# A change to a kernel

A Trainium2 kernel in raw Bass. Each change is traced through the code before it is run; then its result is given, and at the end why.

## The inputs

From the reference program:

~~~python
D_MODEL = 1024
BATCH = 1
SEQ = 256
DEPTH = 2
D_MIX = D_MODEL
HG_HEADS = 4
HG_WIDTH = D_MIX // 4
HG_HEAD_DIM = HG_WIDTH // HG_HEADS
HG_KEY_DIM = 64
HG_CHUNK = 16
LRU_WIDTH = D_MIX // 4
LRU_BLOCKS = 4
LRU_BLOCK_DIM = LRU_WIDTH // LRU_BLOCKS
CONV_WIDTH = 4
LRU_C = 8.0
DA_WIDTH = D_MIX - HG_WIDTH - LRU_WIDTH
DA_HEADS = 4
DA_HEAD_DIM = DA_WIDTH // (2 * DA_HEADS)
Q_BLOCK = 128
D_FF = 3584
N_EXPERTS = 8
TOP_K = 2
N_DENSE = (DEPTH + 1) // 2
N_MOE = DEPTH // 2
DN_ALPHA = (2.0 * DEPTH) ** 0.25
DN_BETA = (8.0 * DEPTH) ** -0.25
EPS = 1e-5
PROJ_SIZES = (HG_HEADS * HG_KEY_DIM, HG_HEADS * HG_KEY_DIM, HG_WIDTH, HG_WIDTH,
              LRU_WIDTH, LRU_WIDTH, DA_WIDTH, DA_WIDTH, DA_WIDTH)
PROJ_SPLITS = tuple(sum(PROJ_SIZES[:i + 1]) for i in range(len(PROJ_SIZES) - 1))
D_PROJ = sum(PROJ_SIZES)
kernel_name = 'hybrid_hgrn2_rglru_diffattn_moe_deepnorm'
~~~

The reference program's inputs, by name, type and shape:

~~~text
x: float32 [1, 256, 1024]
w_in: float32 [2, 1024, 3072]
w_out: float32 [2, 1024, 1024]
hg_lb_logits: float32 [2, 256]
hg_norm_g: float32 [2, 256]
lru_conv_w: float32 [2, 4, 256]
lru_conv_b: float32 [2, 256]
lru_wa: float32 [2, 4, 64, 64]
lru_ba: float32 [2, 256]
lru_wx: float32 [2, 4, 64, 64]
lru_bx: float32 [2, 256]
lru_lambda: float32 [2, 256]
da_lq1: float32 [2, 64]
da_lk1: float32 [2, 64]
da_lq2: float32 [2, 64]
da_lk2: float32 [2, 64]
da_norm_g: float32 [2, 512]
ln1_g: float32 [2, 1024]
ln1_b: float32 [2, 1024]
ln2_g: float32 [2, 1024]
ln2_b: float32 [2, 1024]
ffn_wg: float32 [1, 1024, 3584]
ffn_wu: float32 [1, 1024, 3584]
ffn_wd: float32 [1, 3584, 1024]
router_w: float32 [1, 1024, 8]
moe_wg: float32 [1, 8, 1024, 3584]
moe_wu: float32 [1, 8, 1024, 3584]
moe_wd: float32 [1, 8, 3584, 1024]
~~~

## The kernel

This version passes the check below. Parts that the changes do not touch are left out, as marked.

~~~python
import math
from contextlib import ExitStack
import concourse.bass as bass
from concourse import mybir
P = 128
SLOT_RAW = 3
SLOT_SPLIT = 3
AHEAD = 3
PIECE = 2048
FAR = -3.0e38
def decoder_trunk(nc, x, w_in, w_out, hg_lb_logits, hg_norm_g, lru_conv_w, lru_conv_b, lru_wa, lru_ba,
                  lru_wx, lru_bx, lru_lambda, da_lq1, da_lk1, da_lq2, da_lk2, da_norm_g,
# ... lines 13 to 16 left out
    _, SEQ, D = x.shape
    DEPTH = w_in.shape[0]
    TB = SEQ // P
    DC = D // P
    NCOL = w_in.shape[2] // 256
    F = ffn_wg.shape[2]
    FB = F // 512
    E = moe_wg.shape[1]
    TOP_K = 2
    HALF = P // 2
    HEAVY, OVER = 3, 5
    COLS = E + OVER
# ... lines 29 to 38 left out
    N_MIX = NCOL + len(OUT_ORDER)
    N_FFN = 6 * FB
    MIX0 = [l * (N_MIX + N_FFN) for l in range(DEPTH)]
    DENSE0 = MIX0[0] + N_MIX
    MOE0 = MIX0[1] + N_MIX
    NB = FB // 2 + 1
    ITEM0 = MOE0 + 12
    SEAM0 = ITEM0 + N_FFN - 14
    RING, ONCE = 14, 5
# ... lines 48 to 52 left out
    with ctx:
        def sb(name, shape, dt=f32, where=ctx):
            return where.enter_context(nc.sbuf_tensor(name, shape, dt))
        def sem(name):
            return ctx.enter_context(nc.semaphore(name))
        with ExitStack() as places:
            ring_t = [sb(f"raw{k}", [P, PIECE], f32, places) for k in range(SLOT_RAW + AHEAD + SLOT_SPLIT + 2)]
# ... lines 60 to 63 left out
        with ExitStack() as places:
            once_t = [sb(f"once{k}", [P, PIECE], f32, places) for k in range(ONCE)]
# ... lines 66 to 70 left out
        xres = sb("xres", [P, TB, D])
        ident = sb("ident", [P, P])
        iota_row = sb("iota_row", [P, P])
        before = sb("before", [P, P], bf16)
# ... lines 75 to 81 left out
        iota_half = sb("iota_half", [P, P])
# ... lines 83 to 87 left out
        lam_sum = sb("lam_sum", [1, 2 * DEPTH])
        lam_one = sb("lam_one", [1, DEPTH])
        lam_neg = sb("lam_neg", [P, DEPTH])
        lb = sb("lb", [P, DEPTH, 2])
        lb_rest = sb("lb_rest", [P, DEPTH, 2])
        lb_tmp = sb("lb_tmp", [P, 8])
        decay = sb("decay", [P, 2 * DEPTH])
        decay_neg = sb("decay_neg", [P, 2 * DEPTH])
# ... lines 96 to 103 stand in the diff
        rstd = sb("rstd", [P, TB])
        with ExitStack() as mixer_only:
            def mb(name, shape, dt=f32):
# ... lines 107 to 146 left out
        hid2 = [hid[:, 0:512], hid1[:, :]]
        with ExitStack() as places:
            extra_t = [sb(f"extra{k}", [P, PIECE], f32, places) for k in range(3)]
# ... lines 150 to 156 stand in the diff
        best_f = sb("best_f", [P, TB, 8])
        hot = sb("hot", [P, TOP_K, TB, E])
        gates = sb("gates", [P, 4, TB])
        routed = sb("routed", [P, TB, E], bf16)
        combine = sb("combine", [P, TB, E])
        place = sb("place", [P, TB, E])
# ... lines 163 to 166 left out
        count_sb = sb("count_sb", [P, E])
# ... lines 168 to 175 left out
        slot_gate = sb("slot_gate", [P, TB, COLS])
        slot_at = sb("slot_at", [P, TB, COLS])
# ... lines 178 to 181 left out
        gate_tok = sb("gate_tok", [P, TB])
# ... lines 183 to 185 left out
        pick = hid1[:, 0:SEQ].rearrange("p (t n) -> p t n", t=TB)
# ... lines 187 to 192 left out
        bank = [ctx.enter_context(nc.psum_tensor(f"bank{k}", [P, 512], f32)) for k in range(8)]
        full = [sem(f"full{k}") for k in range(SLOT_RAW)]
        got = [sem(f"got{k}") for k in range(RING)]
        got_once = [sem(f"got_once{k}") for k in range(ONCE)]
        hi_ready, lo_ready, used = sem("hi_ready"), sem("lo_ready"), sem("used")
        x_in = [sem(f"x_in{t}") for t in range(TB)]
        vec_in, gate_in, lam_in, norm_in, rw_in, stored = [
            sem(n) for n in "vec_in gate_in lam_in norm_in rw_in stored".split()]
        consts, consts2, lam_taken, vecT_done, vec_done, lam_exp, lam_done, lamB_done, lx_blank = [
            sem(n) for n in "consts consts2 lam_taken vecT_done vec_done lam_exp lam_done lamB_done lx_blank".split()]
        early_done, x_ready, xT_done, xT_hi_ready, xT_lo_ready, norm_used = [
            sem(n) for n in "early_done x_ready xT_done xT_hi_ready xT_lo_ready norm_used".split()]
        taken, f_ready, logf_done, qk_ready, rel_done, exp_done, side_done, level_done, level_taken = [
            sem(n) for n in ("taken f_ready logf_done qk_ready rel_done exp_done side_done "
                             "level_done level_taken").split()]
        xc_ready, gates_done, act_lru, tanh_done, root_in, root_done, gelu_in, gelu_sig, lru_out, lru_hi = [
            sem(n) for n in ("xc_ready gates_done act_lru tanh_done root_in root_done gelu_in gelu_sig "
                             "lru_out lru_hi").split()]
        score_done, score_taken, max_done, prob_done, ratio_done, w_done, wT_done, wT_taken = [
            sem(n) for n in "score_done score_taken max_done prob_done ratio_done w_done wT_done wT_taken".split()]
        hpv_done, hsq_done, hms_done, hstd_done, hgate_done, hout_done, hT_done, hT_hi_ready, mix_lo = [
            sem(n) for n in "hpv_done hsq_done hms_done hstd_done hgate_done hout_done hT_done hT_hi_ready mix_lo".split()]
        dpv_done, dsq_done, dms_done, dstd_done, dout_done, dT_done, dT_hi_ready = [
# ... lines 216 to 223 stand in the diff
            sem(n) for n in ("m_pick m_pickT m_pick_out m_slot m_gath m_xg_tok m_xgT m_xg_hi m_xg_lo "
                             "m_back m_acc").split()]
        m_silu, m_h, m_T, m_T_hi, m_T_lo, m_y_full, m_y_half = [
            sem(n) for n in "m_silu m_h m_T m_T_hi m_T_lo m_y_full m_y_half".split()]
        dve_step, act_step, pool_step = sem("dve_step"), sem("act_step"), sem("pool_step")
        def ring(c, turns=0):
            return c % SLOT_RAW, c % SLOT_SPLIT, 16 * (c // SLOT_RAW + 1) + 16 * (TURN // SLOT_RAW) * turns, c + TURN * turns
        actT = [t[:, :].rearrange("p (c t) -> p c t", c=DC) for t in (actT_hi, actT_lo)]
        xg_hi, xg_lo = actT_lo[:, 0:DC * P], actT_lo[:, DC * P:2 * DC * P]
        hT_hi, hT_lo = mixT_lo[:, 0:8 * P], mixT_lo[:, 8 * P:16 * P]
        xg = [t.rearrange("p (c t) -> p c t", c=DC) for t in (xg_hi, xg_lo)]
        hT = [t.rearrange("p (c t) -> p c t", c=8) for t in (hT_hi, hT_lo)]
        places = [SLOT_RAW + k for k in range(AHEAD)] + [(MOE0 + k) % SLOT_RAW for k in range(SLOT_RAW)] + [
            SLOT_RAW + AHEAD + (MOE0 + k) % SLOT_SPLIT for k in range(SLOT_SPLIT)] + [
            SLOT_RAW + AHEAD + SLOT_SPLIT + 1, SLOT_RAW + AHEAD + SLOT_SPLIT]
        parts = part_t + w_lo + [actT_hi, mixT_hi]
        ring_w = [ring_t[k][:, :] for k in places]
# ... lines 241 to 248 stand in the diff
        def early(c, i):
            return isinstance(i, int) and i == 0 and c - MOE0 < RING
        def slot_of(c, i=None):
            return c - MOE0 if early(c, i) else (c - MOE0 - ONCE) % RING
        def landed_at(c, i):
            return 16 if early(c, i) else 16 * ((c - MOE0 - ONCE) // RING + 1) + 16 * (N_FFN // RING) * i
        SILU_AT = [SEAM0 + 4, ITEM0, ITEM0 + 12, ITEM0 + 22]
        HID_AT = [SEAM0 + 8, ITEM0 + 4, ITEM0 + 16, ITEM0 + 24]
        def at(p):
            return SEAM0 + p if p < 8 else SEAM0 + p + 2 if p < 12 else SEAM0 + p - 32 if p >= 40 else ITEM0 + p - 12
# ... lines 259 to 264 stand in the diff
            return (1, (2 * r, 2 * r + 1)) if r < 2 else (0, tuple(range(DA_HEADS)))
        in_v = w_in.rearrange("l (c p) (b n) -> l b p c n", p=P, n=256)
        out_v = w_out.rearrange("l (q c p) n -> l q p c n", p=P, c=2)
# ... lines 268 to 277 left out
        def _(sp):
            def load(c, src, turns=0, reuse=True):
                slot, _, _, n = ring(c, turns)
                if reuse:
                    sp.wait_ge(lo_ready, n - SLOT_RAW + 1)
                dst = raw[slot][:, :].rearrange("p (c n) -> p c n", c=src.shape[1])
                sp.dma_start(dst, src).then_inc(full[slot], 16)
            def load_vectors():
                rows = [(hg_lb_logits, C_LB, 4), (hg_norm_g, C_HGN, 4), (lru_conv_b, C_CB, 4), (lru_ba, C_BA, 4),
                        (lru_bx, C_BX, 4), (lru_lambda, C_LAM, 4), (da_norm_g, C_DAN, 8)]
                for v, at, n in rows:
                    sp.dma_start(vec_rows[at:at + n, :], v.rearrange("l (c p) -> (l c) p", p=P)).then_inc(vec_in, 16)
                sp.dma_start(vec_rows[C_CW:C_CW + 16, :],
                             lru_conv_w.rearrange("l j (c p) -> (l j c) p", p=P)).then_inc(vec_in, 16)
                for k, v in enumerate((da_lq1, da_lk1, da_lq2, da_lk2)):
                    sp.dma_start(lam_rows[:, k, :], v.rearrange("(a l) d -> a (l d)", a=1)).then_inc(lam_in, 16)
            def load_router():
                sp.dma_start(rw[:, :, :], router_w[0].rearrange("(c p) e -> p c e", p=P)).then_inc(rw_in, 16)
            def load_mixer(l):
                for j in range(NCOL):
                    load(MIX0[l] + j, in_v[l, ORDER[j]], reuse=MIX0[l] + j >= SLOT_RAW)
                    if l == 0 and j == 0:
                        for t in range(TB):
                            sp.dma_start(xres[:, t, :], x[0, t * P:(t + 1) * P, :]).then_inc(x_in[t], 16)
# ... lines 302 to 305 left out
                for j, q in enumerate(OUT_ORDER):
                    load(MIX0[l] + NCOL + j, out_v[l, q])
            def load_piece(c, i, src, flat=False, first=False):
                k = c - MOE0
                slot = slot_of(c, 0 if first else i)
                where, landed = ring_w[slot], got[slot]
                if not first or k >= 2 * RING + ONCE:
                    sp.wait_ge(used, c + N_FFN * i - RING + 1)
                elif k >= RING + ONCE:
# ... lines 315 to 324 stand in the diff
                    sp.wait_ge(mix_lo, 4 * DEPTH)
# ... lines 326 to 332 stand in the diff
                if b < NB - 1:
                    for q in pieces:
                        load_piece(c + q, i, moe_up_v[m][e, :, 2 * q:2 * q + 2, 1024 * b:1024 * b + 1024], first=first)
                else:
                    for q in range(2):
                        load_piece(c + q, i, moe_up_v[m][e, :, 4 * q:4 * q + 4, 1024 * b:1024 * b + 512], first=first)
            def load_down(c, e, b, i, first=False, pieces=range(4)):
                for d in pieces if b < NB - 1 else range(2):
# ... lines 341 to 350 stand in the diff
                load_up(ITEM0 + 8, 0, e, 2, i, first)
                load_up(ITEM0 + 12, 1, e, 2, i, first)
                load_down(ITEM0 + 16, e, 1, i, first)
                load_up(ITEM0 + 20, 0, e, 3, i, first)
                load_up(ITEM0 + 22, 1, e, 3, i, first)
                load_down(ITEM0 + 24, e, 2, i, first)
                if last:
                    load_down(SEAM0, e, 3, i)
            def load_seam(e, e_next, i):
                load_up(SEAM0, 0, e_next, 0, i)
                load_up(SEAM0 + 4, 1, e_next, 0, i)
                load_down(SEAM0 + 8, e, 3, i)
                load_up(SEAM0 + 10, 0, e_next, 1, i)
            load_mixer(0)
            with sp.Fori(0, FB) as fb:
                for h in range(2):
                    for m in range(2):
                        load(DENSE0 + 2 * h + m, up_v[m][2 * fb + h], fb)
                for h in range(2):
# ... lines 370 to 375 stand in the diff
            load_blocks(0, 0, False, True)
            sp.wait_ge(items_done, 1)
            n_first = sp.value_load(item_i[0:1, 0:1], min_val=1, max_val=1 + OVER)
            def expert(col):
                return sp.value_load(item_i[0:1, bass.ds(col + 1, 1)], min_val=0, max_val=E - 1)
            def next_item(col, next_col, i, last=False):
                e = expert(col)
# ... lines 383 to 393 left out
            for q in range(2 * TB):
                sp.wait_ge(x_ready, 2 * TB * (2 * DEPTH - 1) + q + 1)
                cols = slice(q % 2 * 512, (q % 2 + 1) * 512)
                sp.dma_start(out[0, q // 2 * P:(q // 2 + 1) * P, cols], xres[:, q // 2, cols]).then_inc(stored, 16)
            sp.wait_ge(stored, 16 * 2 * TB)
# ... lines 399 to 401 left out
            def step(ins):
                count[0] += 1
                ins.then_inc(pool_step, 1)
                pool.wait_ge(pool_step, count[0])
# ... lines 406 to 473 left out
        def _(pe):
            def product(o, a, b, first, last):
                pe.matmul(o, a[0], b[0], start=first, stop=False, skip_group_check=True)
                pe.matmul(o, a[1], b[0], start=False, stop=False, skip_group_check=True)
                return pe.matmul(o, a[0], b[1], start=False, stop=last, skip_group_check=True)
# ... lines 479 to 482 left out
            def keep_clock(k, times, width=512):
                for _ in range(times):
                    pe.matmul(bank[k][:, 0:width], zeros[:, :], keep[0][:, 0:width] if width > P else zeros[:, :],
                              start=True, stop=True)
            def add_zero(k, times):
                for _ in range(times):
                    pe.matmul(bank[k][:, :], zeros[:, :], keep[0][:, :], start=False, stop=False,
                              skip_group_check=True)
            def transpose_x(n):
                for q in range(2 * TB):
# ... lines 493 to 498 left out
                    else:
                        pe.wait_ge(x_ready, 2 * TB * (n - 1) + q + 1)
                    for c in range(4):
                        last = pe.transpose(bank[q][:, c * P:(c + 1) * P],
                                            xres[:, t, (4 * h + c) * P:(4 * h + c + 1) * P], ident[:, :])
                    last.then_inc(xT_done, 1)
# ... lines 505 to 510 stand in the diff
                    pe.wait_ge(taken, NCOL * l + j - 3)
                for g in range(2):
                    for c in range(DC):
                        if ORDER[j] in TOKEN_MAJOR:
                            a = [t[:, c, g * P:(g + 1) * P] for t in actT]
# ... lines 516 to 520 left out
                last.then_inc(used, 1)
# ... lines 522 to 558 left out
            def scores(l, r):
                if r == 0:
                    pe.wait_ge(taken, NCOL * l + 9)
# ... lines 562 to 581 left out
            def out_project(l, j, between=None):
# ... lines 583 to 588 left out
                last.then_inc(used, 1)
            def out_project_attention(l):
                for t in range(TB):
                    for j in (2, 3):
# ... lines 593 to 597 left out
                        if t == 1:
                            last.then_inc(used, 1)
# ... lines 600 to 618 left out
            for l in range(DEPTH):
# ... lines 620 to 622 left out
                for j in range(NCOL):
                    project(l, j)
                    if j == 0 and l == 0:
                        pe.wait_ge(vec_in, 16 * 8)
                        pe.transpose(bank[7][:, 0:N_VEC], vec_rows[:, :], ident[0:N_VEC, 0:N_VEC]).then_inc(vecT_done, 1)
# ... lines 628 to 642 left out
                pe.wait_ge(taken, NCOL * (l + 1))
# ... lines 644 to 672 left out
                for h in range(DA_HEADS):
                    for t in range(TB):
                        last = pe.transpose(bank[4 + h // 2][:, (h % 2) * SEQ + t * P:(h % 2) * SEQ + (t + 1) * P],
                                            dout[:, t, h * P:(h + 1) * P], ident[:, :])
                last.then_inc(dT_done, 1)
# ... lines 678 to 686 stand in the diff
                with pe.Fori(0, FB) as fb:
                    for k in range(4):
                        w = piece(DENSE0 + k, 256, fb)
                        for g in range(2):
                            for c in range(DC):
                                last = product(bank[k][:, g * SEQ:(g + 1) * SEQ],
                                               [t[:, c, g * P:(g + 1) * P] for t in w],
                                               [t[:, c, :] for t in actT], c == 0, c == DC - 1)
                        last.then_inc(used, 1)
                    for h in range(2):
                        w = piece(DENSE0 + 4 + h, D, fb)
                        pe.wait_ge(d_lo, 2 * fb + h + 1)
                        for t in range(TB):
                            for c in range(2):
                                for n in range(2):
                                    last = product(bank[4 + 2 * t + n][:, :],
                                                   [m[:, 2 * h + c, t * P:(t + 1) * P] for m in mixT],
                                                   [v[:, c, n * 512:(n + 1) * 512] for v in w], False, True)
# ... lines 705 to 720 stand in the diff
            pe.matmul(bank[4][:, E:2 * E], all_ones[:, :], routed[:, 0, :], start=False, stop=True)
# ... lines 722 to 728 stand in the diff
                return [t.rearrange("p (c n) -> p c n", n=width)
                        for t in (w_hi[k][:, :], ring_lo[slot_of(at(p))])]
            def whole_piece(c, width, i):
                k = once_of(c, i)
                if k is not None:
                    pe.wait_ge(got_once[k], 16)
                    return once_w[k].rearrange("p (c n) -> p c n", n=width)
                pe.wait_ge(got[slot_of(c, i)], landed_at(c, i))
                return ring_w[slot_of(c, i)].rearrange("p (c n) -> p c n", n=width)
            def up_full(f, p, m, wide=True):
                for q in range(4 if wide else 2):
# ... lines 740 to 745 left out
                    last.then_inc(used, 1)
            def up_half(c0, m, i, wide=True):
                width = 512 if wide else 256
                for q in range(4 if wide else 2):
                    w = whole_piece(c0 + q, 2 * width, i)
                    for k in range(2 if wide else 4):
                        c = 2 * q + k if wide else 4 * q + k
                        for r in range(2):
                            last = pe.matmul(bank[m][HALF * r:HALF * r + HALF, 0:width],
                                             xh[:, c % 4, HALF * (c // 4):HALF * (c // 4) + HALF],
                                             w[:, k, width * r:width * r + width], start=c == 0, stop=c == DC - 1,
                                             skip_group_check=True, tile_position=(0, HALF * r))
                    last.then_inc(used, 1)
# ... lines 759 to 768 left out
            def down_full(f, p, n, pieces=range(4), first=False):
                pe.wait_ge(m_T_lo, n)
                for d in pieces:
# ... lines 772 to 777 left out
                    last.then_inc(used, 1)
            def down_half(c, n, i, wide=True, first=False):
                pe.wait_ge(m_T_lo, n)
                for d in range(4 if wide else 2):
                    w = whole_piece(c + d, D, i)
                    r, j = (d // 2, d % 2) if wide else (d, 0)
                    for k in range(2):
                        for m in range(2):
                            last = pe.matmul(bank[4][HALF * m:HALF * m + HALF, :],
                                             hTh[:, 2 * j + k, HALF * r:HALF * r + HALF],
                                             w[:, k, m * 512:(m + 1) * 512],
                                             start=first and d + k == 0, stop=False, skip_group_check=True,
# ... lines 790 to 795 stand in the diff
                    last = pe.matmul(bank[3][:, SEQ:SEQ + 1], pick[:, t, :], gate_tok[:, t:t + 1],
                                     start=t == 0, stop=t == TB - 1)
                last.then_inc(m_pickT, 1)
            def gather_full(n):
                pe.wait_ge(m_pick, n)
                for h in range(2):
                    for t in range(TB):
                        last = pe.matmul(bank[6 + h][:, :], pick[:, t, :], xs[:, t, h * 512:(h + 1) * 512],
# ... lines 804 to 806 left out
            def gather_half(n):
                pe.wait_ge(m_pick, n)
                for t in range(TB):
                    for r in range(2):
                        last = pe.matmul(bank[6][HALF * r:HALF * r + HALF, :], pick[:, t, 0:HALF],
                                         xs[:, t, r * 512:(r + 1) * 512], start=t == 0, stop=t == TB - 1,
                                         skip_group_check=True, tile_position=(0, HALF * r))
# ... lines 814 to 955 left out
        def _(act):
            count = [0]
            def step(ins):
                count[0] += 1
                ins.then_inc(act_step, 1)
                act.wait_ge(act_step, count[0])
            def hi(c, turns=0):
                slot, k, landed, n = ring(c, turns)
                act.wait_ge(full[slot], landed)
                if c >= SLOT_SPLIT:
                    act.wait_ge(used, n - SLOT_SPLIT + 1)
                act.activation(w_hi[k][:, :], raw[slot][:, :], ACT.Copy).then_inc(hi_ready, 1)
            def xT_hi(n):
                for q in range(2 * TB):
                    act.wait_ge(xT_done, 2 * TB * n + q + 1)
                    act.activation(xT_part(0, q), bank[q][:, :].rearrange("p (c t) -> p c t", c=4),
                                   ACT.Copy).then_inc(xT_hi_ready, 1)
# ... lines 973 to 988 left out
            def take_weights(l, n):
                act.wait_ge(wT_done, 3 * l + n + 1)
                act.activation(pairT[:, :, (1, 2, 0)[n], :, :],
                               bank[(6, 7, 5)[n]][:, :].rearrange("p (g h t) -> p g h t", g=2, h=2),
                               ACT.Copy).then_inc(wT_taken, 1)
            for l in range(DEPTH):
# ... lines 995 to 999 left out
                for j in range(NCOL):
                    hi(MIX0[l] + j + 3)
                    act.wait_ge(used, MIX0[l] + j + 1)
# ... lines 1003 to 1070 left out
                    if j == 8:
                        act.wait_ge(lru_out, l + 1)
                        act.activation(mixT_hi[:, 2 * SEQ:4 * SEQ], lr[:, :], ACT.Copy).then_inc(lru_hi, 1)
# ... lines 1074 to 1082 stand in the diff
                last.then_inc(hsq_done, 1)
                act.wait_ge(hms_done, l + 1)
                act.activation(head_r[:, :], head_ms[:, :], ACT.Sqrt, bias=eps[:, :],
                               scale=1.0 / HG_DIM).then_inc(hstd_done, 1)
                hi(MIX0[l] + N_MIX - 1)
# ... lines 1088 to 1105 left out
                for h in range(DA_HEADS):
                    last = act.activation(mixT_hi[:, (4 + h) * SEQ:(5 + h) * SEQ],
                                          bank[4 + h // 2][:, (h % 2) * SEQ:(h % 2 + 1) * SEQ], ACT.Copy,
# ... lines 1109 to 1111 left out
                if l == 0:
                    hi(DENSE0)
                norm_std(2 * l, 0)
# ... lines 1115 to 1123 stand in the diff
                        act.activation(hid_sig[:, 0:512], bank[2 * h][:, :], ACT.Silu).then_inc(d_silu, 1)
                        act.wait_ge(d_h, 2 * fb + h + 1)
                        act.activation(mixT_hi[:, h * 512:(h + 1) * 512], hid2[h], ACT.Copy).then_inc(d_hi, 1)
# ... lines 1127 to 1135 left out
            act.wait_ge(x_ready, 2 * TB * (2 * DEPTH - 1))
            for t in range(TB):
                act.activation(xs[:, t, :], xres[:, t, :], ACT.Copy).then_inc(xs_done, 1)
            act.wait_ge(gap_done, 1)
            act.activation(gates[:, 0, :], gates[:, 3, :], ACT.Exp).then_inc(gap_exp, 1)
            def hi_part(f, p, i):
# ... lines 1142 to 1144 left out
                act.wait_ge(used, c + N_FFN * i - back + 1)
                act.activation(w_hi[(split_count(f, p) - 1) % SLOT_SPLIT][:, :], ring_w[slot_of(c)],
                               ACT.Copy).then_inc(hi_ready, 1)
            def silu_full(n, done, wide=True):
                act.wait_ge(used, done)
# ... lines 1150 to 1153 left out
            def silu_half(n, done, wide=True, first=False):
                act.wait_ge(used, done)
# ... lines 1156 to 1159 left out
            def turned_full(n, wide=True):
                act.wait_ge(m_T, n)
                for k in range(2 if wide else 1):
                    act.activation(hT_hi[:, k * 512:(k + 1) * 512], bank[6 + k][:, :], ACT.Copy).then_inc(m_T_hi, 1)
# ... lines 1164 to 1168 left out
            def rows_half(n):
                act.wait_ge(m_gath, n)
                act.activation(xg_tok[:, 0:512], bank[6][:, :], ACT.Copy).then_inc(m_xg_tok, 1)
            def pick_out(n):
                act.wait_ge(m_pickT, n)
                act.activation(picked_next[:, :], bank[3][:, 0:SEQ + 1], ACT.Copy).then_inc(m_pick_out, 1)
            def pick_taken(n):
                act.wait_ge(m_pick_out, n)
                act.activation(pickT[:, :], picked_next[:, 0:SEQ], ACT.Copy)
                act.activation(gate_slot[:, :], picked_next[:, SEQ:SEQ + 1], ACT.Copy).then_inc(m_slot, 1)
            def gathered_full(n):
                act.wait_ge(m_xgT, n)
                for k in range(2):
                    act.activation(xg_hi[:, k * 512:(k + 1) * 512], bank[6 + k][:, :],
                                   ACT.Copy).then_inc(m_xg_hi, 1)
            def output_full(n, done):
                act.wait_ge(used, done)
# ... lines 1186 to 1189 left out
            def output_half(n, done):
                act.wait_ge(used, done)
                act.wait_ge(m_slot, n)
                act.activation(y_tok[:, 0:512], bank[4][:, :], ACT.Copy, scale=gate_slot[:, :]).then_inc(m_y_half, 1)
# ... lines 1194 to 1286 left out
        def _(dve):
            count = [0]
            def step(ins):
                count[0] += 1
                ins.then_inc(dve_step, 1)
                dve.wait_ge(dve_step, count[0])
            def lo(c, turns=0):
                slot, k, _, n = ring(c, turns)
                dve.wait_ge(hi_ready, n + 1)
                dve.tensor_tensor(w_lo[k][:, :], raw[slot][:, :], w_hi[k][:, :].bitcast(f32),
                                  ALU.subtract).then_inc(lo_ready, 1)
            def mark(ins):
                count[0] += 1
                ins.then_inc(dve_step, 1)
                return count[0]
            def xT_lo_part(n, q):
                dve.wait_ge(xT_hi_ready, 2 * TB * n + q + 1)
                dve.tensor_tensor(xT_part(1, q), bank[q][:, :].rearrange("p (c t) -> p c t", c=4),
                                  xT_part(0, q).bitcast(f32), ALU.subtract).then_inc(xT_lo_ready, 1)
            def xT_lo(n):
                for q in range(2 * TB):
                    xT_lo_part(n, q)
            def half(t, h):
                return xres[:, t, h * 512:(h + 1) * 512]
            def norm_statistics(n, t, first=None):
# ... lines 1312 to 1314 left out
                for h in range(2):
                    if first is not None:
                        dve.wait_ge(dve_step, made[h])
                    last = mark(dve.bn_stats(stats[:, t, h, :], half(t, h)))
                dve.wait_ge(dve_step, last)
                dve.bn_aggr(mean_var[:, t, :], stats[:, t, :, :].rearrange("p a b -> p (a b)")).then_inc(var_done, 1)
            def norm_apply(n, t):
# ... lines 1322 to 1328 left out
                dve.wait_ge(dve_step, r)
                for h in range(2):
                    dve.scalar_tensor_tensor(half(t, h), half(t, h), rstd[:, t:t + 1],
                                             norm_gb[:, 1, h * 512:(h + 1) * 512], ALU.mult,
                                             ALU.add).then_inc(x_ready, 1)
            def residual_norm(n, first, early, early_count, count_used):
                dve.wait_ge(early, early_count)
                norm_statistics(n, 0, first)
                norm_apply(n, 0)
                dve.wait_ge(used, count_used)
                norm_statistics(n, 1, first)
# ... lines 1340 to 1346 stand in the diff
                v, o = [t[:, :].rearrange("p (b two h) -> p b two h", two=2, h=h) for t in (r, rel[m % 2])]
                edge = v[:, :, 0, h - 1:h].to_broadcast((P, 2 * SEQ // (2 * h), h))
                dve.tensor_tensor(o[:, :, 0, :], edge, v[:, :, 0, :], ALU.subtract)
                dve.tensor_tensor(o[:, :, 1, :], v[:, :, 1, :], edge, ALU.subtract).then_inc(rel_done, 1)
# ... lines 1351 to 1452 left out
            for l in range(DEPTH):
# ... lines 1454 to 1464 left out
                dve.wait_ge(taken, NCOL * l + 2)
# ... lines 1466 to 1469 left out
                dve.wait_ge(dve_step, last)
# ... lines 1471 to 1483 left out
                dve.wait_ge(taken, NCOL * l + 3)
                for j in range(4):
                    made = []
                    for c in range(2):
# ... lines 1488 to 1492 left out
                        else:
                            dve.wait_ge(dve_step, conv_step[c])
# ... lines 1495 to 1497 left out
                dve.wait_ge(dve_step, last)
                dve.sem_inc(xc_ready, 1)
                for m in range(1, HG_LEVELS):
                    if m == 1 and l == 0:
                        dve.wait_ge(lamB_done, 1)
                        dve.tensor_scalar(lam_neg[:, :], bank[7][:, 0:DEPTH], -1.0, None, ALU.mult).then_inc(lam_taken, 1)
# ... lines 1504 to 1508 left out
                    if m == 1:
                        dve.wait_ge(taken, NCOL * l + 4)
# ... lines 1511 to 1513 left out
                    if m == 3:
# ... lines 1515 to 1518 left out
                        dve.scalar_tensor_tensor(lt, lgelu, 1.0, lt, ALU.add, ALU.mult).then_inc(root_in, 1)
# ... lines 1520 to 1527 left out
                    if m == 6:
                        dve.wait_ge(lru_hi, l + 1)
                        s = slice(2 * SEQ, 4 * SEQ)
                        dve.tensor_tensor(mixT_lo[:, s], lr[:, :], mixT_hi[:, s].bitcast(f32),
                                          ALU.subtract).then_inc(mix_lo, 1)
# ... lines 1533 to 1571 left out
                for h in range(DA_HEADS):
                    if h % 2 == 0:
                        dve.wait_ge(dT_hi_ready, 2 * l + h // 2 + 1)
                    s = slice((4 + h) * SEQ, (5 + h) * SEQ)
                    last = dve.scalar_tensor_tensor(mixT_lo[:, s], bank[4 + h // 2][:, (h % 2) * SEQ:(h % 2 + 1) * SEQ],
                                                    da_g[:, 4 * l + h:4 * l + h + 1], mixT_hi[:, s].bitcast(f32),
                                                    ALU.mult, ALU.subtract)
                    if h % 2:
# ... lines 1580 to 1592 stand in the diff
                        dve.wait_ge(d_silu, 2 * fb + h + 1)
                        dve.tensor_tensor(hid2[h], hid_sig[:, 0:512], bank[2 * h + 1][:, :], ALU.mult).then_inc(d_h, 1)
                        dve.wait_ge(d_hi, 2 * fb + h + 1)
                        s = slice(h * 512, (h + 1) * 512)
                        dve.tensor_tensor(mixT_lo[:, s], hid2[h], mixT_hi[:, s].bitcast(f32),
                                          ALU.subtract).then_inc(d_lo, 1)
                    for k in range(2, 5):
                        lo(DENSE0 + k, fb)
                    hidden(0)
                    lo(DENSE0 + 5, fb)
                    hidden(1)
# ... lines 1604 to 1618 stand in the diff
            for k in range(TOP_K):
                last = mark(dve.tensor_tensor(hot[:, k, :, :], iota_row[:, 0:E].unsqueeze(1).to_broadcast((P, TB, E)),
# ... lines 1621 to 1626 stand in the diff
            step(dve.tensor_tensor(gates[:, 2, :], gates[:, 0, :], gates[:, 1, :], ALU.mult))
            for t in range(TB):
                last = mark(dve.tensor_scalar(combine[:, t, :], hot[:, 0, t, :], gates[:, 1, t:t + 1], None, ALU.mult))
            dve.wait_ge(dve_step, last)
# ... lines 1631 to 1642 stand in the diff
                                       size_key[:, :].unsqueeze(2).to_broadcast((P, E, E)), ALU.is_gt))
                step(dve.reduce_sum(order[:, :], above[:, :, :], axis=AX))
                mark(dve.tensor_copy(cap[:, 0:1], order[:, 0:1]))
                step(dve.tensor_scalar(cap[:, 1:E], order[:, 1:E], HEAVY + 0.5, float(HALF), ALU.is_lt, ALU.mult))
                mark(dve.tensor_scalar(low[:, :], order[:, :], HEAVY + 0.5, None, ALU.is_lt))
                step(dve.tensor_scalar(cap[:, :], cap[:, :], float(HALF), None, ALU.add))
                step(dve.tensor_tensor(excess[:, :], count_sb[:, :], cap[:, :], ALU.subtract))
# ... lines 1650 to 1653 left out
            def order_overflow():
# ... lines 1655 to 1678 left out
                dve.wait_ge(dve_step, a)
# ... lines 1680 to 1685 left out
            def order_slots():
# ... lines 1687 to 1690 left out
                dve.wait_ge(dve_step, b)
# ... lines 1692 to 1695 left out
            def lo_part(f, p):
                slot = slot_of(at(p))
                dve.wait_ge(hi_ready, split_count(f, p))
                dve.tensor_tensor(ring_lo[slot], ring_w[slot], w_hi[(split_count(f, p) - 1) % SLOT_SPLIT][:, :].bitcast(f32),
                                  ALU.subtract).then_inc(lo_ready, 1)
            def hidden_full(n, done, wide=True):
                dve.wait_ge(m_silu, n)
                dve.wait_ge(used, done)
# ... lines 1704 to 1707 left out
            def hidden_half(n, done, wide=True):
                dve.wait_ge(m_silu, n)
                dve.wait_ge(used, done)
                width = 512 if wide else 256
                dve.tensor_tensor(hid[:, 0:width], hid_sig[:, 0:width], bank[1][:, 0:width], ALU.mult).then_inc(m_h, 1)
            def turned_full(f, b, wide=True):
                for k in range(2 if wide else 1):
                    s = slice(k * 512, (k + 1) * 512)
                    dve.wait_ge(m_T_hi, 7 * f + 2 * b + k + 1)
                    last = dve.tensor_tensor(hT_lo[:, s], bank[6 + k][:, :], hT_hi[:, s].bitcast(f32), ALU.subtract)
                last.then_inc(m_T_lo, 1)
            def turned_half(n, wide=True, to=2):
                dve.wait_ge(m_T, n)
# ... lines 1721 to 1729 stand in the diff
                    dve.wait_ge(m_xg_hi, 2 * f + k + 1)
                    last = dve.tensor_tensor(xg_lo[:, s], bank[6 + k][:, :], xg_hi[:, s].bitcast(f32), ALU.subtract)
# ... lines 1732 to 1735 left out
            def accumulate(i, full):
                for q in range(2 * TB):
# ... lines 1738 to 1740 left out
                    dve.tensor_tensor(half(t, h), half(t, h), bank[4 + 2 * t + h][:, :], ALU.add).then_inc(m_acc, 1)
# ... lines 1742 to 1793 left out
            def seam_half_half(i):
                gathered_half(i + 2)
# ... lines 1796 to 1802 stand in the diff
            order_experts()
            hidden_half(1, MOE0 + 8)
# ... lines 1805 to 1853 left out
~~~

## The check

Each version is built for the chip and then run in the instruction-level simulator with its race detector on. The run must end, and the outputs must be finite and agree with the reference within bounds. A version can fail by a data race, a semaphore race, a deadlock, NaN or inf, wrong values, a read of memory that it has not written, or a refusal by the build. The simulator fills memory that was never written with NaN and refuses most reads of bytes that still belong to an earlier tile.

## Change 1, to the kernel above

~~~diff
--- before.py
+++ after.py
@@ -96,8 +96,6 @@
         soft = sb("soft", [P, 4, 2 * DEPTH])
         da_g = sb("da_g", [P, DEPTH * 4])
         rw = sb("rw", [P, DC, E])
-        rw_hi = sb("rw_hi", [P, DC, E], f32r)
-        rw_lo = sb("rw_lo", [P, DC, E], f32r)
         stats = sb("stats", [P, TB, 2, 6])
         mean_var = sb("mean_var", [P, TB, 2])
         std = sb("std", [P, TB])
@@ -150,7 +148,6 @@
         extra_part = [sb(f"extra_part{k}", [P, PIECE], f32r) for k in range(3)]
         xg_tok = sb("xg_tok", [P, D])
         picked_next = sb("picked_next", [P, SEQ + 1])
-        logitT = sb("logitT", [E, SEQ])
         logit = sb("logit", [P, TB, E])
         best = sb("best", [P, TB, 8])
         best_at = sb("best_at", [P, TB, 8], u32)
@@ -216,8 +213,8 @@
             sem(n) for n in "dpv_done dsq_done dms_done dstd_done dout_done dT_done dT_hi_ready".split()]
         soft_ready, decay_done, var_done, ln_std = [sem(n) for n in "soft_ready decay_done var_done ln_std".split()]
         d_silu, d_h, d_hi, d_lo, dense_early = [sem(n) for n in "d_silu d_h d_hi d_lo dense_early".split()]
-        rw_hi_done, rw_split, logitT_done, logitT_taken, logit_done, gap_done, gap_exp = [
-            sem(n) for n in "rw_hi_done rw_split logitT_done logitT_taken logit_done gap_done gap_exp".split()]
+        x_whole, x_whole_end, logit_done, gap_done, gap_exp, m_gate = [
+            sem(n) for n in "x_whole x_whole_end logit_done gap_done gap_exp m_gate".split()]
         routed_done, rank_done, items_done, xs_done, xs_free = [
             sem(n) for n in "routed_done rank_done items_done xs_done xs_free".split()]
         m_pick, m_pickT, m_pick_out, m_slot, m_gath, m_xg_tok, m_xgT, m_xg_hi, m_xg_lo, m_back, m_acc = [
@@ -241,8 +238,8 @@
         ring_lo = [parts[k][:, :] for k in places]
         ring_w[SLOT_RAW + AHEAD:SLOT_RAW + AHEAD] = [t[:, :] for t in extra_t]
         ring_lo[SLOT_RAW + AHEAD:SLOT_RAW + AHEAD] = [t[:, :] for t in extra_part]
-        once_w = [once_t[(MOE0 + k) % SLOT_SPLIT][:, :] for k in range(SLOT_SPLIT)] + [
-            once_t[SLOT_SPLIT][:, :], once_t[SLOT_SPLIT + 1][:, :]]
+        once_w = [once_t[SLOT_SPLIT + 1][:, :]] + [once_t[(MOE0 + k) % SLOT_SPLIT][:, :] for k in range(SLOT_SPLIT)] + [
+            once_t[SLOT_SPLIT][:, :]]
         def once_of(c, i):
             k = c - MOE0 - RING
             return k if isinstance(i, int) and i == 0 and 0 <= k < ONCE else None
@@ -259,6 +256,9 @@
         def lin(p):
             return at(p) - N_FFN if p < 12 else at(p)
         mixT = [t[:, :].rearrange("p (c t) -> p c t", c=DC) for t in (mixT_hi, mixT_lo)]
+        x_whole_t = ring_t[SLOT_RAW + AHEAD + SLOT_SPLIT][:, :].rearrange("p (c t) -> p c t", c=DC)
+        def x_whole_part(q):
+            return x_whole_t[:, 4 * (q % 2):4 * (q % 2) + 4, q // 2 * P:(q // 2 + 1) * P]
         def xT_part(k, q):
             return actT[k][:, 4 * (q % 2):4 * (q % 2) + 4, q // 2 * P:(q // 2 + 1) * P]
         def round_heads(r):
@@ -315,10 +315,10 @@
                     sp.wait_ge(used, c - RING - ONCE + 1)
                 elif k >= RING:
                     where, landed = once_w[once_of(c, i)], got_once[once_of(c, i)]
-                    if k == RING + ONCE - 1:
-                        sp.wait_ge(logitT_done, 1)
+                    if k == RING:
+                        sp.wait_ge(used, MIX0[1] + NCOL)
                     else:
-                        sp.wait_ge(used, MOE0 + min(k - RING - 2, 0))
+                        sp.wait_ge(used, MOE0 + min(k - RING - 3, 0))
                 elif AHEAD <= k < AHEAD + SLOT_RAW:
                     sp.wait_ge(lo_ready, c - AHEAD - SLOT_RAW + 1)
                 elif AHEAD + SLOT_RAW <= k < AHEAD + SLOT_RAW + 3:
@@ -326,7 +326,7 @@
                 elif AHEAD + SLOT_RAW + 3 <= k < RING - 1:
                     sp.wait_ge(used, MOE0 + min(k - RING + 3, 0))
                 elif k == RING - 1:
-                    sp.wait_ge(logitT_done, 1)
+                    sp.wait_ge(logit_done, TB)
                 dst = where if flat else where.rearrange("p (c n) -> p c n", c=src.shape[1])
                 sp.dma_start(dst, src).then_inc(landed, 16)
             def load_up(c, m, e, b, i, first=False, pieces=range(4)):
@@ -341,10 +341,10 @@
                     load_piece(c + d, i, moe_down_v[2 * FB * e + 4 * b + d], True, first)
             def load_blocks(e, i, last, first=False):
                 if first:
-                    load_up(ITEM0, 1, e, 1, i, first, (0, 2, 3))
-                    load_down(ITEM0 + 4, e, 0, i, first, (0, 1))
+                    load_up(ITEM0, 1, e, 1, i, first, (0, 3))
+                    load_down(ITEM0 + 4, e, 0, i, first, (0, 1, 2))
                     load_up(ITEM0, 1, e, 1, i, first, (1,))
-                    load_down(ITEM0 + 4, e, 0, i, first, (2, 3))
+                    load_down(ITEM0 + 4, e, 0, i, first, (3,))
                 else:
                     load_up(ITEM0, 1, e, 1, i)
                     load_down(ITEM0 + 4, e, 0, i)
@@ -370,6 +370,7 @@
                     load(DENSE0 + 4 + h, down_v[2 * fb + h], fb)
             load_router()
             load_mixer(1)
+            load_up(ITEM0, 1, 0, 1, 0, True, (2,))
             load_up(MOE0, 0, 0, 0, 0, True, (3,))
             load_up(MOE0 + 4, 1, 0, 0, 0, True)
             load_up(MOE0 + 8, 0, 0, 1, 0, True)
@@ -505,6 +506,31 @@
                 if n:
                     keep_clock(7, 6)
                 pe.wait_ge(xT_lo_ready, 2 * TB * (n + 1))
+            def route_x():
+                def turn(q):
+                    pe.wait_ge(x_ready, 4 * TB * DEPTH - 2 * TB + q + 1)
+                    for c in range(4):
+                        last = pe.transpose(bank[q][:, c * P:(c + 1) * P],
+                                            xres[:, q // 2, (4 * (q % 2) + c) * P:(4 * (q % 2) + c + 1) * P], ident[:, :])
+                    last.then_inc(xT_done, 1)
+                def logits(t, chunks):
+                    for c in chunks:
+                        last = pe.matmul(bank[5][:, t * E:(t + 1) * E], x_whole_t[:, c, t * P:(t + 1) * P], rw[:, c, :],
+                                         start=c == 0, stop=c == DC - 1, skip_group_check=True)
+                    return last
+                turn(0)
+                turn(1)
+                keep_clock(7, 6)
+                pe.wait_ge(rw_in, 16)
+                pe.wait_ge(x_whole, 2)
+                logits(0, range(DC)).then_inc(logit_done, 1)
+                turn(2)
+                turn(3)
+                keep_clock(7, 2)
+                pe.wait_ge(x_whole, 3)
+                logits(1, range(4))
+                pe.wait_ge(x_whole_end, 1)
+                logits(1, range(4, DC)).then_inc(logit_done, 1)
             def project(l, j):
                 w = piece(MIX0[l] + j, 256)
                 if j >= 4:
@@ -678,9 +704,10 @@
                 add_zero(0, 8)
                 out_project_attention(l)
                 keep_clock(7, 8)
+                if l:
+                    route_x()
+                    continue
                 transpose_x(2 * l + 1)
-                if l:
-                    continue
                 for k in range(4):
                     pe.matmul(bank[4 + k][:, :], zeros[:, :], keep[0][:, :], start=True, stop=False,
                               skip_group_check=True)
@@ -705,16 +732,7 @@
                             if t == 0:
                                 last.then_inc(dense_early, 1)
                         last.then_inc(used, 1)
-            pe.wait_ge(rw_split, 1)
-            for c in range(DC):
-                last = product(bank[4][0:E, 0:SEQ], [rw_hi[:, c, :], rw_lo[:, c, :]], [a[:, c, :] for a in actT],
-                               c == 0, c == DC - 1)
-            last.then_inc(logitT_done, 1)
-            keep_clock(6, 6)
-            pe.wait_ge(logitT_taken, 1)
-            for t in range(TB):
-                last = pe.transpose(bank[5][:, t * E:(t + 1) * E], logitT[:, t * P:(t + 1) * P], ident[0:E, 0:E])
-            last.then_inc(logit_done, 1)
+            keep_clock(6, 5)
             pe.wait_ge(routed_done, 1)
             pe.matmul(bank[4][:, 0:E], before[:, :], routed[:, 0, :], start=True, stop=True)
             pe.matmul(bank[4][:, E:2 * E], before[:, :], routed[:, 1, :], start=True, stop=False)
@@ -722,7 +740,7 @@
             pe.matmul(bank[4][:, 2 * E:3 * E], all_ones[:, :], routed[:, 0, :], start=True, stop=False)
             pe.matmul(bank[4][:, 2 * E:3 * E], all_ones[:, :], routed[:, 1, :], start=False,
                       stop=True).then_inc(rank_done, 1)
-            keep_clock(3, 8)
+            keep_clock(3, 4)
             def split_piece(f, p, width):
                 pe.wait_ge(lo_ready, split_count(f, p))
                 k = (split_count(f, p) - 1) % SLOT_SPLIT
@@ -790,6 +808,7 @@
                                              tile_position=(0, HALF * m))
                     last.then_inc(used, 1)
             def take_pick(n):
+                pe.wait_ge(m_gate, n)
                 for t in range(TB):
                     pe.transpose(bank[3][:, t * P:(t + 1) * P], pick[:, t, :], ident[:, :])
                 for t in range(TB):
@@ -1074,9 +1093,6 @@
                     if j >= 10:
                         softmax(l, j - 10)
                 softmax(l, 2)
-                if l == DEPTH - 1:
-                    act.wait_ge(rw_in, 16)
-                    act.activation(rw_hi[:, :, :], rw[:, :, :], ACT.Copy).then_inc(rw_hi_done, 1)
                 act.wait_ge(hpv_done, l + 1)
                 for t in range(TB):
                     last = act.activation(hsq[:, t * 256:(t + 1) * 256], bank[4 + t][:, 0:256], ACT.Square)
@@ -1115,9 +1131,13 @@
                 if l == 0:
                     hi(DENSE0 + 1)
                 norm_std(2 * l, 1)
+                if l:
+                    for q in range(3):
+                        act.wait_ge(xT_done, 2 * TB * (2 * l + 1) + q + 1)
+                        act.activation(x_whole_part(q), bank[q][:, :].rearrange("p (c t) -> p c t", c=4),
+                                       ACT.Copy).then_inc(x_whole, 1)
+                    continue
                 xT_hi(2 * l + 1)
-                if l:
-                    continue
                 with act.Fori(0, FB) as fb:
                     def hidden(h):
                         act.wait_ge(used, DENSE0 + 2 * h + 2 + TURN * fb)
@@ -1340,7 +1360,6 @@
                 norm_apply(n, 1)
                 dve.wait_ge(x_ready, 2 * TB * (n + 1))
                 dve.sem_inc(norm_used, 1)
-                xT_lo(n + 1)
             def relative(l, m):
                 h = 1 << (m - 1)
                 r = run[0 if h <= 8 else 1 if h <= 32 else 2]
@@ -1580,13 +1599,10 @@
                         last.then_inc(mix_lo, 1)
                 if l == 0:
                     lo(DENSE0)
-                if l == DEPTH - 1:
-                    dve.wait_ge(rw_hi_done, 1)
-                    dve.tensor_tensor(rw_lo[:, :, :], rw[:, :, :], rw_hi[:, :, :].bitcast(f32),
-                                      ALU.subtract).then_inc(rw_split, 1)
                 residual_norm(2 * l, 0, early_done, l + 1, m0 + N_MIX)
                 if l:
                     continue
+                xT_lo(2 * l + 1)
                 lo(DENSE0 + 1)
                 with dve.Fori(0, FB) as fb:
                     def hidden(h):
@@ -1604,15 +1620,13 @@
                     lo(DENSE0 + 6, fb)
                     lo(DENSE0 + 7, fb)
                 residual_norm(1, 4, dense_early, 2 * FB, DENSE0 + N_FFN)
-            dve.wait_ge(logitT_done, 1)
-            dve.tensor_copy(logitT[:, :], bank[4][0:E, 0:SEQ]).then_inc(logitT_taken, 1)
-            dve.wait_ge(logit_done, 1)
-            step(dve.tensor_copy(logit[:, :, :], bank[5][:, 0:TB * E].rearrange("p (t e) -> p t e", t=TB)))
+                xT_lo(2)
+            dve.wait_ge(xT_done, 4 * TB * DEPTH)
+            dve.tensor_copy(x_whole_part(3), bank[3][:, :].rearrange("p (c t) -> p c t", c=4)).then_inc(x_whole_end, 1)
             for t in range(TB):
-                last = mark(dve.max(best[:, t, :], logit[:, t, :]))
-            dve.wait_ge(dve_step, last)
-            dve.tensor_tensor(gates[:, 3, :], best[:, :, 1], best[:, :, 0], ALU.subtract).then_inc(gap_done, 1)
-            for t in range(TB):
+                dve.wait_ge(logit_done, t + 1)
+                step(dve.tensor_copy(logit[:, t, :], bank[5][:, t * E:(t + 1) * E]))
+                step(dve.max(best[:, t, :], logit[:, t, :]))
                 last = mark(dve.max_index(best_at[:, t, :], best[:, t, :], logit[:, t, :]))
             dve.wait_ge(dve_step, last)
             step(dve.tensor_copy(best_f[:, :, :], best_at[:, :, :]))
@@ -1621,6 +1635,19 @@
                                               best_f[:, :, k:k + 1].to_broadcast((P, TB, E)), ALU.is_equal))
             dve.wait_ge(dve_step, last)
             dve.tensor_tensor(routed[:, :, :], hot[:, 0, :, :], hot[:, 1, :, :], ALU.add).then_inc(routed_done, 1)
+            dve.tensor_tensor(gates[:, 3, :], best[:, :, 1], best[:, :, 0], ALU.subtract).then_inc(gap_done, 1)
+            def choose_rows(col, slots):
+                for t in range(TB):
+                    last = dve.tensor_scalar(pick[:, t, :], slots, slot_at[:, t, col], None, ALU.is_equal)
+                last.then_inc(m_pick, 1)
+            def choose_gates(col):
+                dve.tensor_copy(gate_tok[:, :], slot_gate[:, :, col].rearrange("p t a -> p (t a)")).then_inc(m_gate, 1)
+            dve.wait_ge(rank_done, 1)
+            rank = bank[4][:, 0:TB * E].rearrange("p (t e) -> p t e", t=TB)
+            step(dve.scalar_tensor_tensor(place[:, :, :], rank, 1.0, routed[:, :, :], ALU.add, ALU.mult))
+            step(dve.tensor_scalar(slot_at[:, :, 0:1], place[:, :, 0:1], -1.0, None, ALU.add))
+            choose_rows(slice(0, 1), iota_half[:, :])
+            mark(dve.tensor_copy(count_sb[:, :], bank[4][:, 2 * E:3 * E]))
             dve.wait_ge(gap_exp, 1)
             step(dve.tensor_scalar(gates[:, 1, :], gates[:, 0, :], 1.0, None, ALU.add))
             step(dve.reciprocal(gates[:, 1, :], gates[:, 1, :]))
@@ -1631,12 +1658,9 @@
             for t in range(TB):
                 last = mark(dve.scalar_tensor_tensor(combine[:, t, :], hot[:, 1, t, :], gates[:, 2, t:t + 1],
                                                      combine[:, t, :], ALU.mult, ALU.add))
-            dve.wait_ge(rank_done, 1)
-            rank = bank[4][:, 0:TB * E].rearrange("p (t e) -> p t e", t=TB)
-            step(dve.scalar_tensor_tensor(place[:, :, :], rank, 1.0, routed[:, :, :], ALU.add, ALU.mult))
-            step(dve.tensor_scalar(slot_at[:, :, 0:1], place[:, :, 0:1], -1.0, None, ALU.add))
+            dve.wait_ge(dve_step, last)
             step(dve.tensor_copy(slot_gate[:, :, 0:1], combine[:, :, 0:1]))
-            mark(dve.tensor_copy(count_sb[:, :], bank[4][:, 2 * E:3 * E]))
+            choose_gates(slice(0, 1))
             def order_experts():
                 step(dve.scalar_tensor_tensor(size_key[:, :], count_sb[:, :], float(E), tie[:, :], ALU.mult, ALU.add))
                 step(dve.tensor_tensor(above[:, :, :], size_key[:, :].unsqueeze(1).to_broadcast((P, E, E)),
@@ -1721,9 +1745,8 @@
                 k = 4 if wide else 2
                 dve.tensor_copy(hTh[:, 0:k, :].rearrange("p k r -> p (k r)"), bank[to][:, 0:k * P]).then_inc(m_T_lo, 1)
             def choose(col, slots):
-                for t in range(TB):
-                    dve.tensor_scalar(pick[:, t, :], slots, slot_at[:, t, col], None, ALU.is_equal)
-                dve.tensor_copy(gate_tok[:, :], slot_gate[:, :, col].rearrange("p t a -> p (t a)")).then_inc(m_pick, 1)
+                choose_rows(col, slots)
+                choose_gates(col)
             def gathered_full(f):
                 for k in range(2):
                     s = slice(k * 512, (k + 1) * 512)
@@ -1796,7 +1819,6 @@
                 turned_half(NB * i + 4, False)
                 hidden_half(NB * i + 5, HID_AT[0] + N_FFN * i)
                 accumulate(i, False)
-            choose(slice(0, 1), iota_half[:, :])
             dve.wait_ge(xs_done, TB)
             dve.tensor_scalar(xres[:, :, :], xres[:, :, :], ALPHA, None, ALU.mult).then_inc(m_acc, 4)
             gathered_half(1)
~~~

### Trace

1. Hunks in order.
- rw_hi, rw_lo, logitT: allocations removed.
- Semaphores rw_hi_done, rw_split, logitT_done, logitT_taken go; x_whole, x_whole_end, m_gate come.
- once_w rotated: once_t[4] is first, once_t[3] last.
- x_whole_t: a view of ring_t[9] as (8, 256), with x_whole_part(q).
- load_piece: k = 14 waits `used`, k = 15..18 use k-17, k = 13 waits logit_done.
- load_blocks: pieces reordered; ITEM0+2 is loaded right after load_mixer(1).
- PE: route_x (banks 0..3, 5, 7) replaces transpose_x for l = 1; the product and logitT block goes; keep_clock counts shrink; take_pick waits m_gate.
- ACT: the rw split goes; three copies into x_whole_part.
- DVE: xT_lo moves out of residual_norm to two call sites; logits per t; choose split into rows and gates; first choice moved forward.

2. Constants. SEQ 256 gives TB = 2; D 1024 gives DC = 8; DEPTH = 2; E = 8; RING = 14; ONCE = 5. PIECE 2048 = 8 * 256, so x_whole_t fills its buffer exactly. SBUF only shrinks.

3. Is slot 13 the buffer of x_whole_t? `places` ends with SLOT_RAW + AHEAD + SLOT_SPLIT + 1 = 10, then 9. With three extras inserted at index 6, ring_w[12] is ring_t[10] and ring_w[13] is ring_t[9]. The load into it waits `logit_done, TB` = 2, met after the last logits matmul. The Trainium skill states that matmuls complete in program order, so all reads of x_whole_t precede that load.

4. Which name shares ring_t[9]? The declaring lines 60 to 63 are left out. `parts = part_t + w_lo + [actT_hi, mixT_hi]` indexed by the same places suggests actT_hi. Its last readers would be the layer 1 projections; ACT has waited `used, MIX0[l] + j + 1` for every j before its copies. No overlap appears on the printed lines.

5. once_w. k = 14 takes once_t[4] and waits used >= MIX0[1] + NCOL. k = 15, 16, 17 wait MOE0-2, MOE0-1, MOE0, matching w_hi-like places rotated by MOE0 (piece MOE0-3 is used at count MOE0-2). k = 18 takes once_t[3] at used >= MOE0. Whether once_t[4] is actT_lo rests on left-out lines 66 to 70. It is consistent: the old wait was for the logit product, and now xT_lo is not called after layer 1's mixer norm.

6. Load order on SP. ITEM0+2 is k = 14; ITEM0+0 is k = 12, +3 is 15, down 0..2 are 16..18, up 1 is 13, down 3 is 19, which waits used >= MOE0+1. Every piece of the first item is still loaded once: ups 0, 3, 1 plus the early 2; downs 0, 1, 2, 3. The count holds.

7. xT_lo calls. Formerly residual_norm(n) called xT_lo(n+1): norm 0 gave xT_lo(1), norm 1 gave xT_lo(2), norm 2 gave xT_lo(3). Now xT_lo(2*0+1) and xT_lo(2) remain and the third is dropped. Nothing printed waits for xT_lo_ready beyond 12: transpose_x(3) is gone.

8. route_x, first instruction: `pe.wait_ge(x_ready, 4 * TB * DEPTH - 2 * TB + q + 1)`. Numbers: 16 - 4 + q + 1, so 13, 14, 15, 16 for q = 0..3. What value does x_ready have after the layer 1 mixer norm? norm_apply does `.then_inc(x_ready, 1)` for h in range(2), two per t, four per norm. residual_norm then waits `x_ready, 2 * TB * (n + 1)`: for n = 0, 1, 2 that is 4, 8, 12. So the norm that feeds the router brings it to 12, one short of 13.

9. Could the 13 be intended in another counting? The removed transpose_x(3) waited `x_ready, 2 * TB * (n - 1) + q + 1` = 9..12. ACT waits `x_ready, 2 * TB * (2 * DEPTH - 1)` = 12 for the finished mixer output. SP waits `2 * TB * (2 * DEPTH - 1) + q + 1` = 13..16 before storing the result, so increments 13..16 belong to the last norm after the experts. The offset 12 is the right one for xT_done, which counts the initial transpose too (ACT waits 12 + q + 1), but x_ready lags it by four.

10. Can anything on DVE bring the thirteenth increment first? After residual_norm(2) and `continue`, DVE reaches `dve.wait_ge(xT_done, 4 * TB * DEPTH)` = 16. xT_done stands at 12 after transposes n = 0, 1, 2, and raising it needs turn(0) on PE, which waits x_ready 13. DVE would produce that only after the expert phase, behind this very wait. Cycle: PE waits DVE, DVE waits PE. ACT also stops at xT_done >= 13. SP stops at logit_done for k = 13, if not sooner. Some of norm_apply (lines 1322 to 1328) is left out, but the wait of 2 * TB * (n + 1) on the passing path and SP's final thresholds fix four increments a norm.

11. Remaining places. The logits matmul has f32 on both sides, f32 output at columns t*8 of bank 5. t = 1 opens with start while group t = 0 is finished; clearing written bits leaves its data. But DVE may copy bank 5 columns 0..7 after logit_done 1 while PE begins logits(1, range(4)), which waits only x_whole 3. The Trainium skill says a TensorE write and a VectorE read of one bank and quadrant at once is an error. The DVE copy is not ordered before it, so a possible second fault lies beyond the stall; it is never reached.

12. m_gate: take_pick waits n; choose_gates increments once per choice, the first before order_experts. choose_rows posts m_pick on the second write of the same queue. gate_tok is now written after m_pick, and the m_gate wait covers its PE read. `mark(...)` of the last combine is now followed by `dve.wait_ge(dve_step, last)`. gates[:, 3] is read by ACT after gap_done. These close.

13. Weighing. The stall at turn(0) is met on every schedule: x_ready reaches 12 and PE asks for 13. The bank 5 overlap is only possible and lies behind it. The forecast is a deadlock in the second layer's router, with PE, ACT and DVE each waiting and no output stored.

Verdict before the run: it deadlocks (chance of passing: 3 in 100).

### Result

The version deadlocked.

~~~text
DeadlockException: Deadlock detected!
simulate(): machine quiescent with 57 timeline(s) still parked — deadlock:
  core 0 I-10818: parked on SemWait { wait: SyncWait { sync_type: semaphore, id: 144, ant_name: Some("xT_done"), wait_mode: sem_ge_imm, wait_value: Some(16), wait_reg: None }, receive_overhead_ns: 7 }
  core 0 I-215: parked on SemWait { wait: SyncWait { sync_type: semaphore, id: 202, ant_name: Some("logit_done"), wait_mode: sem_ge_imm, wait_value: Some(2), wait_reg: None }, receive_overhead_ns: 0 }
[cut]
~~~

## Trying a fix

Steps 8 to 10 found it: the router's turn asks x_ready for 13, four beyond its 9. The printed lines match: DVE parked on xT_done 16, SP on logit_done 2; the rest is cut. Waits of 9 to 12 are needed.

~~~diff
--- before.py
+++ after.py
@@ -509,5 +509,5 @@
             def route_x():
                 def turn(q):
-                    pe.wait_ge(x_ready, 4 * TB * DEPTH - 2 * TB + q + 1)
+                    pe.wait_ge(x_ready, 4 * TB * DEPTH - 4 * TB + q + 1)
                     for c in range(4):
                         last = pe.transpose(bank[q][:, c * P:(c + 1) * P],
~~~

The waits become 9 to 12, the increments of the layer 1 mixer norm, so each transpose reads a finished quarter of xres and xT_done can reach 16. The hidden risks are the possible bank 5 overlap of step 11, on disjoint columns, and the buffer sharing on left-out lines. The bank 5 overlap was not reached before, and the other printed thresholds agree with their counts, so a pass is likely. Chance of passing: 86 in 100.

The patched version failed with a data race.

~~~text
PsumBankConflict: PSUM bank conflict (core 0): PE WRITE(bank5) and the earlier DVE READ(bank5) both use PSUM bank 5, partitions 0-31, and nothing orders them: the earlier instruction is DVE instruction #439 and engine PE is only synchronized with DVE instructions through #437. Two engines may not access one 2048-byte PSUM bank within the same 32-partition quadrant at the same time, reads included and whether or not their bytes overlap (here partitions 0-127 on DVE and 0-127 on PE): the bank is one single-ported RAM per partition and the hardware does not arbitrate. On trn2 the NEFF runs to completion and NRT reports TRAINIUM_NC_ERROR_TYPE_PSUM_COLLISION (NRT_EXEC_COMPLETED_WITH_ERR, code 1004), a colliding read can return corrupted data and a colliding Activation or DVE write is mostly dropped; measured for every pairing of a PE write, an Activation read or write and a DVE read or write in one block, clean across quadrants and across banks. Order the two with a semaphore wait, or put them on different banks. (neuron-cc's scheduler fences such pairs, in a pass concourse does not run; 
~~~

### A second try, on top of the first

The first fault is gone: the run passes the router's waits, and the bank 5 overlap it hid now shows. The DVE read is #439, while PE is ordered only after #437. After logit_done 1, DVE copies bank[5][:, 0:E]. PE meanwhile issues logits(1, ...) into columns E:2*E of the same bank, behind x_whole 3 and x_whole_end 1 only, and neither count waits for that copy. Change 1's per-t copy with one shared bank set this off. A repair needs a wait or two banks. Bank 4 + t keeps the overlap of copy and product that the change wants. Bank 4 held head transposes like bank 5, whose readers are passed by x_ready and x_whole; its next printed writer, the rank product, waits routed_done, after both copies.

~~~diff
--- before.py
+++ after.py
@@ -516,5 +516,5 @@
                 def logits(t, chunks):
                     for c in chunks:
-                        last = pe.matmul(bank[5][:, t * E:(t + 1) * E], x_whole_t[:, c, t * P:(t + 1) * P], rw[:, c, :],
+                        last = pe.matmul(bank[4 + t][:, t * E:(t + 1) * E], x_whole_t[:, c, t * P:(t + 1) * P], rw[:, c, :],
                                          start=c == 0, stop=c == DC - 1, skip_group_check=True)
                     return last
@@ -1626,5 +1626,5 @@
             for t in range(TB):
                 dve.wait_ge(logit_done, t + 1)
-                step(dve.tensor_copy(logit[:, t, :], bank[5][:, t * E:(t + 1) * E]))
+                step(dve.tensor_copy(logit[:, t, :], bank[4 + t][:, t * E:(t + 1) * E]))
                 step(dve.max(best[:, t, :], logit[:, t, :]))
                 last = mark(dve.max_index(best_at[:, t, :], best[:, t, :], logit[:, t, :]))
~~~

DVE reads bank 4 while PE writes bank 5, and reads bank 5 only after logit_done 2, so no pair shares a bank unordered. No count or space changes. The new risk is an earlier user of bank 4 on left-out lines, but layer 0 writes that bank at the same point without a further wait. Faults in the later pick and gate split could still appear. Chance of passing: 85 in 100.

The patched version passed the check.

The run confirms both patches together; the patched version was not run on a chip. It cures the collision: `bank[4 + t]` on both the PE and DVE side takes the pair off one bank and adds no wait. Nothing of the change is given up. A wait on PE until DVE has copied `logit[:, 0, :]` would also serve, at the cost of that overlap. The left-out users of bank 4 stay unread, though the check found no conflict there. The second try's comparison with layer 0 does not hold exactly: there the write of bank 4 follows the wait on `xT_lo_ready` at the end of `transpose_x`, which `route_x` does not have.

## Why change 1 failed

The deciding rule comes from the code: a wait cannot pass when the increment it needs stands behind a wait that depends on it. The Trainium skill's page on debugging hangs lists unsatisfiable semaphore waits as a cause of kernel hangs, so a chip would hang too (not run).

Before the change, `transpose_x` counted `x_ready` with its own offset, `2 * TB * (n - 1)`, and left `xT_done` to its own count.

The second fault follows the rule that step 11 names: two engines may not use one bank and quadrant at once, even at disjoint columns. One `logit_done`, posted after both transposes into bank 5, had kept the DVE copy behind all of PE's writes there. Posting it once per t released the copy while PE still had that bank to write.

The trace in hindsight. The forecast was right. Steps 8 and 10 decided it, and they hold.

Step 11 named a second fault, PE writing bank 5 while DVE may read it, and called it only possible. The first try's run bore it out once the stall was gone. The patched version removes it with a bank for each t.

Steps 4 and 5 rested on left-out allocation lines, and step 4's sharing with `actT_hi` was a guess. The patched version's pass shows no conflict there, but does not show which buffers share a place.

To carry over. When a wait is rewritten for one stage of a counted sequence, recount that semaphore's own increments up to the stage. Here `xT_done` counts one more group of four than `x_ready`, so an offset right for one is four too high for the other. When one completion is split into several, check also that each early reader is ordered against every other engine's access to the same PSUM bank and quadrant, or shares them with none.
